# A change to a kernel

A Trainium2 kernel in raw Bass. Each change is traced through the code before it is run; then its result is given, and at the end why.

## The inputs

From the reference program:

~~~python
D_MODEL = 1024
BATCH = 1
SEQ = 1024
DEPTH = 1
DEC_BATCH = 8
DEC_SEQ = 4
PAST_LEN = 1024
PAGE_SIZE = 128
MIX_WIDTH = D_MODEL
GLA_WIDTH = MIX_WIDTH // 2
GLA_HEADS = 4
GLA_DV = GLA_WIDTH // GLA_HEADS
GLA_DK = GLA_DV // 2
GLA_KEY = GLA_HEADS * GLA_DK
GLA_GATE_RANK = 16
GLA_GATE_TAU = 16.0
GLA_CHUNK = 64
DSA_WIDTH = MIX_WIDTH - GLA_WIDTH
DSA_HEADS = 8
DSA_HEAD_DIM = DSA_WIDTH // DSA_HEADS
DSA_KV_HEADS = 2
DSA_KV_WIDTH = DSA_KV_HEADS * DSA_HEAD_DIM
IDX_HEADS = 4
IDX_DIM = 64
TOPK_MAX = 256
Q_BLOCK = 128
N_GROUPS = 4
EXPERTS_PER_GROUP = 4
N_EXPERTS = N_GROUPS * EXPERTS_PER_GROUP
TOP_K_IN_GROUP = 2
D_EXPERT = 256
EPS = 1e-6
IN_SIZES = (GLA_KEY, GLA_KEY, GLA_WIDTH, GLA_GATE_RANK, GLA_WIDTH,
            DSA_WIDTH, DSA_KV_WIDTH, DSA_KV_WIDTH, IDX_HEADS * IDX_DIM, IDX_DIM, IDX_HEADS)
IN_TOTAL = sum(IN_SIZES)
kernel_name = "hymba_gla_dsa_hmoe_adaln_step"
_gather_rows = jax.vmap(lambda a, i: a[i])
~~~

The reference program's inputs, by name, type and shape:

~~~text
x_prompt: float32 [1, 1024, 1024]
x_sample: float32 [8, 4, 1024]
cache_k: float32 [1, 80, 128, 2, 64]
cache_v: float32 [1, 80, 128, 2, 64]
cache_idx_k: float32 [1, 80, 128, 64]
state_gla: float32 [1, 8, 4, 64, 128]
page_table: int32 [8, 8]
c_prompt: float32 [1, 1024]
c_sample: float32 [8, 1024]
w_ada: float32 [1, 1024, 6144]
b_ada: float32 [1, 6144]
norm1_g: float32 [1, 1024]
w_in: float32 [1, 1024, 2644]
w_gla_gate2: float32 [1, 16, 256]
b_gla_gate: float32 [1, 256]
gla_norm_g: float32 [1, 128]
w_out: float32 [1, 1024, 1024]
norm2_g: float32 [1, 1024]
w_route_group: float32 [1, 1024, 4]
b_route_group: float32 [1, 4]
w_route_expert: float32 [1, 1024, 16]
b_route_expert: float32 [1, 16]
w_exp_gate: float32 [1, 16, 1024, 256]
w_exp_up: float32 [1, 16, 1024, 256]
w_exp_down: float32 [1, 16, 256, 1024]
final_norm_g: float32 [1024]
~~~

## The kernel

This version passes the check below. Parts that the changes do not touch are left out, as marked.

~~~python
from contextlib import ExitStack
import numpy as np
import concourse.bass as bass
from concourse import mybir
F32 = mybir.dt.float32
F16 = mybir.dt.float16
BF16 = mybir.dt.bfloat16
U16 = mybir.dt.uint16
I32 = mybir.dt.int32
ALU = mybir.AluOpType
ACT = mybir.ActivationFunctionType
AX = mybir.AxisListType
P = 128
D = 1024
KT = D // P
SEQ = 1024
NSEQ = 8
DT = 4
NS = NSEQ * DT
NT = SEQ // P
TILES = NT + 1
TOK = SEQ + NS
# ... lines 23 to 35 left out
NE, EG, DE = 16, 4, 256
BLOCKS = (2 * TOK - NE) // P + NE
SLOTS = BLOCKS * P
# ... lines 39 to 46 left out
W_SLOTS, W_SLOT = 3, 6144
def rows(i):
    return P if i < NT else NS
def cols(i):
    return slice(i * P, i * P + rows(i))
TOKEN_CHUNKS = [(0, 512), (512, 512), (1024, NS)]
def constants():
    s, t = np.arange(P)[:, None], np.arange(P)[None, :]
    n = np.arange(NS)
    same = n[:, None] // DT == n[None, :] // DT
    parts = {
# ... lines 58 to 61 left out
        "ones": np.ones((P, P)),
        "samp_rows": np.concatenate([(s == DT * (4 * half + t // 32) + t % DT) for half in range(2)], axis=1),
        "sel4": (s % NS == np.arange(NS)[None, :]),
        "samp_s_le_t": np.pad(same & (n[:, None] <= n[None, :]), ((0, P - NS), (0, 0))),
        "samp_hidden": np.pad(BIG * ~(same & (n[None, :] <= n[:, None])), ((0, P - NS), (0, 0))),
        "seq_row": np.pad(n[:, None] // DT == np.arange(NSEQ)[None, :], ((0, P - NS), (0, 0))),
        "seq_col": np.broadcast_to((n[None, :] // DT == np.arange(NSEQ)[:, None]).reshape(1, -1), (P, NSEQ * NS)),
# ... lines 69 to 74 stand in the diff
        "place_no": np.broadcast_to(np.arange(P)[None, :], (P, P)),
        "is_token": P * np.arange(TILES)[None, :] + s < TOK,
        "first": np.broadcast_to(np.arange(EG, 0, -1)[None, :], (P, EG)),
        "low_bits": np.broadcast_to([2.0 ** (LOW_BITS - 1 - i) for i in range(LOW_BITS)], (P, LOW_BITS)),
        "eps": np.full((P, 1), EPS),
        "one": np.ones((P, 1)),
    }
    place, at = {}, 0
# ... lines 83 to 85 left out
    table = np.concatenate([np.asarray(a, np.float32) for a in parts.values()], axis=1)
    bits = np.broadcast_to(np.array([1 << (30 - i) for i in range(HIGH_BITS)] + [P - 1], np.int32), (P, HIGH_BITS + 1))
    return np.ascontiguousarray(table), place, np.ascontiguousarray(bits)
def projections():
# ... lines 90 to 92 left out
    first = len(jobs)
# ... lines 94 to 102 left out
    return jobs, first, second, third
# ... lines 104 to 106 left out
        self.engine, self.sem, self.n = engine, sem, 0
    def did(self, instruction):
        instruction.then_inc(self.sem, 1)
        self.n += 1
        return self.n
    def wait(self, n=None):
        self.engine.wait_ge(self.sem, self.n if n is None else n)
def hybrid_decoder_step(nc, place, a, a_out):
    jobs, first_gla, first_gr, first_dq = projections()
    n_jobs = len(jobs)
# ... lines 117 to 123 stand in the diff
        def sem(name):
            return ctx.enter_context(nc.semaphore(name))
        def sems(name, n):
            return [sem(f"{name}{i}") for i in range(n)]
        n_const = sum(w for _, w in place.values())
        const = sb("const", [P, n_const])
        def K(name, r=P):
            at, w = place[name]
            return const[0:r, at:at + w]
        bits = sb("bits", [P, HIGH_BITS + 1], I32)
        pages = sb("pages", [1, NSEQ * PAGES], I32)
# ... lines 135 to 146 left out
        REP, HT, W, KS, G = 0, 7168, 15616, 23808, 38208
        END = G + 10944
        mem = sb("mem", [P, END])
        def at(offset, *shape, r=P):
            n = int(np.prod(shape))
            assert offset + n <= END
            v = mem[0:r, offset:offset + n]
            if len(shape) == 1:
                return v
            names = "abcd"[:len(shape)]
            return v.rearrange(f"p ({' '.join(names)}) -> p {' '.join(names)}",
                               **{names[i]: shape[i] for i in range(1, len(shape))})
# ... lines 159 to 162 left out
        h_t = at(HT, KT, TOK)
        w_dsa = at(W, KT, 580)
        x_in = [at(REP + i * D if i < 7 else W + 5120 + (i - 7) * D, D) for i in range(TILES)]
        w_slot = [at(W, KT, 512), at(W + 4096, KT, 512)]
        dkv = at(KS, TILES, 256)
        dk_t = at(KS + 2304, TOK)
        ik_t = at(KS + 3360, TOK)
        iq_t = at(KS + 4416, 2, TOK)
        ik_rows = at(KS + 6528, TILES, HD)
        glr_t = at(KS + 7104, TOK, r=16)
# ... lines 173 to 208 left out
        psum = ctx.enter_context(nc.psum_tensor("psum", [P, 8, 512], F32))
# ... lines 210 to 274 left out
        w_out = at(W, KT, D)
        gate_a = at(REP, 2, D)
        shift2 = at(REP + 2048, 2, D)
        gain2 = at(REP + 4096, 2, D)
        norm2 = at(REP + 6144, D)
        x1 = at(KS, TILES, D)
        x_again = at(G, 2, D)
        h2 = at(G + 2048, 2, D)
        h2_t = at(G + 4096, 2, KT, P)
        h2_sq = at(G + 6144, D)
        R0 = KS + TILES * D
# ... lines 286 to 301 left out
        ended = at(R0 + 1344, BLOCKS, NE)
        expert_f = at(R0 + 1856, BLOCKS)
        slot_i = sb("slot_i", [P, 2 * TILES], I32)
        expert_i = sb("expert_i", [1, BLOCKS], I32)
        w_at_i = sb("w_at_i", [1, BLOCKS], I32)
        is_new_i = sb("is_new_i", [1, BLOCKS], I32)
        slot_low = at(G + 4096, 2 * TILES, P)
        slot_block = at(G + 6400, 2 * TILES, BLOCKS)
        pair_low = at(R0 + 1888, 2 * TILES)
        pair_block = at(R0 + 1906, 2 * TILES)
        w_at_f = at(R0 + 1924, BLOCKS)
        assert R0 + 1924 + BLOCKS <= G
        low_i = sb("low_i", [P, 2 * TILES], I32)
        ids_i = sb("ids_i", [P, BLOCKS], I32)
        W_DOWN = 2 * KT * DE
        gate_up_at = lambda off: mem[:, bass.ds(off, W_DOWN)].rearrange("p (n k f) -> p n k f", n=2, k=KT)
        down_at = lambda off: mem[:, bass.ds(off + W_DOWN, 2 * D)].rearrange("p (m d) -> p m d", m=2)
        E0 = W_SLOT * W_SLOTS
        x_slot = at(E0, 2, D)
# ... lines 321 to 323 left out
        hid = at(G + 512, 2, DE)
        hid_t = at(G + 1024, 2, 2, P)
        y_rows = at(G + 1536, 2, D)
        y_a = at(0, TILES, D)
        y_b = at(TILES * D, TILES, D)
        assert 2 * TILES * D <= KS
# ... lines 330 to 336 stand in the diff
        top_t = sb("top_t", [P, 7], I32)
        top_try = sb("top_try", [P, 7], I32)
        top_keep = sb("top_keep", [P, 7], I32)
        top_keep_f = sb("top_keep_f", [P, 7])
        top_low = sb("top_low", [P, 7])
# ... lines 342 to 375 left out
        s_mix_g = sem("s_mix_g")
        s_rep2_loaded = sem("s_rep2_loaded")
        s_dq_samp = sem("s_dq_samp")
        s_slots_known = sem("s_slots_known")
        s_ids_known = sem("s_ids_known")
# ... lines 381 to 386 stand in the diff
        s_state_mid = sem("s_state_mid")
        s_o = sem("s_o")
        s_kv = sem("s_kv")
        s_mix_g_turned = sem("s_mix_g_turned")
        s_k_seq_t = sem("s_k_seq_t")
# ... lines 392 to 430 left out
        s_ys = sems("s_y_stored", 2)
# ... lines 432 to 436 left out
        s_yp = sems("s_y_of_tiles", (TILES + 1) // 2)
# ... lines 438 to 444 left out
        turns = [(k, slot, b) for k, (pair, n) in enumerate(groups) for slot in range(2) for b in range(pair[slot] + 1)]
# ... lines 446 to 461 left out
        def load_pages(engine, b, found, name, to, loaded):
            cache = a[name][0]
            for p, page in enumerate(found[b]):
                rows_of_page = cache[bass.ds(page, 1)]
                rows_of_page = rows_of_page.rearrange("a p d -> (a p) d" if len(rows_of_page.shape) == 3 else "a p n d -> (a p) (n d)")
                engine.dma_start(to[:, b % RING, p, :], rows_of_page).then_inc(loaded[b % RING], 16)
        @block.sync
        def _(sp):
# ... lines 470 to 487 left out
            def load_x(k):
                if k % 2 == 0 and k // 2 < TILES // 3:
                    for i in range(3 * (k // 2), 3 * (k // 2) + 3):
                        sp.dma_start(x_in[i][0:rows(i), :], x_dram(i)).then_inc(s_x[k // 2], 16)
# ... lines 492 to 546 left out
            for i in range(TILES):
# ... lines 548 to 551 left out
                sp.dma_start(x_again[0:rows(i), i % 2, :], x_dram(i)).then_inc(s_x[i % 2], 16)
            we = {n: a[n][0] for n in ("w_exp_gate", "w_exp_up", "w_exp_down")}
            def load_gate_up(j, e, to, needed):
                for n, name in enumerate(("w_exp_gate", "w_exp_up")):
                    sp.dma_start(gate_up_at(to)[:, n], we[name][bass.ds(e, 1)].rearrange("e (p k) f -> (e p) k f", k=KT),
                                 **needed).then_inc(s_ew[j % W_SLOTS], 16)
            def load_down(j, e, to, needed):
                sp.dma_start(down_at(to), we["w_exp_down"][bass.ds(e, 1)].rearrange("e (p c) d -> (e p) c d", c=2),
# ... lines 560 to 565 left out
            for j in range(1, BLOCKS):
                e = sp.value_load(expert_i[0:1, j:j + 1], min_val=0, max_val=NE - 1)
                to = sp.value_load(w_at_i[0:1, j:j + 1], min_val=0, max_val=W_SLOT * (W_SLOTS - 1))
                is_new = sp.value_load(is_new_i[0:1, j:j + 1], min_val=0, max_val=1)
                if j >= W_SLOTS:
                    sp.wait_ge(s_gate_up, j - W_SLOTS + 1)
                load_gate_up(j, e, to, {"cond": is_new})
# ... lines 573 to 578 stand in the diff
                sp.dma_start(y, y_b[0:rows(i), i, :]).then_inc(s_yout, 16)
            sp.wait_ge(s_yout, 16 * TILES)
        @block.gpsimd
        def _(pool):
            own = Own(pool, s_own_pool)
            def rep_rows(dst, chunk, loaded):
                c = slice(chunk * D, (chunk + 1) * D)
                pool.dma_start(dst[:, 0, :], m_dram[0:1, c].to_broadcast([P, D])).then_inc(loaded, 16)
# ... lines 587 to 597 left out
            pool.tensor_scalar(iw_sel, K("sel4"), iw_col[:, 0:1], None, ALU.mult).then_inc(s_iw_sel, 1)
# ... lines 599 to 616 left out
            own.did(pool.memset(reset16[:, SEQ:TOK:DT], 0.0))
# ... lines 618 to 620 left out
            own.did(pool.tensor_copy(score[0], K("future")))
            pool.tensor_copy(score[1][:, P:2 * P], K("future"))
# ... lines 623 to 625 left out
            for j in range(2):
                pool.tensor_tensor(q_own[:, :, j, :], gq_t[:, j, SEQ:TOK].unsqueeze(1).to_broadcast([P, NSEQ, NS]),
                                   K("seq_col").rearrange("p (b t) -> p b t", b=NSEQ), ALU.mult)
            pool.wait_ge(s_gla_k_kept, TILES)
            for b in range(NSEQ):
                last = pool.tensor_scalar(k_own[:, b, :], k_rows[0:NS, NT % 2, :, :].rearrange("p j c -> p (j c)"),
                                          K("seq_row", NS)[:, b:b + 1], None, ALU.mult)
# ... lines 633 to 647 left out
            for n in range(2):
                for g in range(GQ):
                    head = (n * GQ + g) * DT
                    last = pool.tensor_copy(dq_samp[n * HD:(n + 1) * HD, :, head:head + DT],
                                            dq_t[n * HD:(n + 1) * HD, g, SEQ:TOK].rearrange("p (b t) -> p b t", t=DT))
# ... lines 653 to 663 left out
            pool.dma_start(norm2, a["norm2_g"].to_broadcast([P, D])).then_inc(s_rep2_loaded, 16)
            for i in range(TILES):
                pool.wait_ge(s_h2, i + 1)
                pool.dma_start(h2_dram[i * P:i * P + rows(i), :], h2[0:rows(i), i % 2, :]).then_inc(s_h2d[i % 2], 16)
# ... lines 668 to 670 left out
            def gather_x(j):
                pool.indirect_dma_start(x_slot[:, j % 2, :], None, h2_dram, bass.IndirectOffsetOnAxis(ids_i[:, j:j + 1], axis=0)).then_inc(s_xs[j % 2], 16)
# ... lines 673 to 676 left out
            pool.dma_start(final_g, a["final_norm_g"].unsqueeze(0).to_broadcast([P, D])).then_inc(s_tailw, 16)
            GATHERED_BEFORE = 2
            for j in range(BLOCKS + GATHERED_BEFORE):
                if j + GATHERED_BEFORE < BLOCKS:
                    pool.wait_ge(s_x_slot_turned, j + 1)
                    gather_x(j + GATHERED_BEFORE)
# ... lines 683 to 696 stand in the diff
        def _(pe):
            ident = K("ident")
            own = Own(pe, s_own_pe)
            pe.wait_ge(s_const, 48)
            pe.wait_ge(s_csig, 1)
# ... lines 702 to 705 left out
            def ada_products(ring, n_pass, k):
# ... lines 707 to 709 left out
                for c in range(4):
                    w = ring[slot][0:P if k < KT else 1, c * ADA_C:(c + 1) * ADA_C]
                    x = c_t[:, k, :] if k < KT else K("ones", 1)[:, 0:QUAD]
                    mm = pe.matmul(psum[QUAD * c:QUAD * (c + 1), 2, :], x, w, start=(k == 0), stop=(k == KT))
                mm.then_inc(s_ada_used, 1)
            def turn_x_tile(i):
# ... lines 716 to 718 left out
                for k in range(KT):
                    t = pe.transpose(psum[:, (0 if i % 2 else 6) + k // 4, (k % 4) * rows(i):(k % 4 + 1) * rows(i)],
                                     x_in[i][0:rows(i), k * P:(k + 1) * P], ident[0:rows(i), 0:rows(i)])
# ... lines 722 to 730 left out
            def project(n):
                kind, i, c = jobs[n]
# ... lines 733 to 735 left out
                if kind in ("tm_dsa", "gv", "gr"):
                    if n == 0:
                        pe.wait_ge(s_w_dsa, 16)
                    if kind == "tm_dsa":
                        pe.wait_ge(s_h_t, 2)
                    if kind == "gv" and i == 0:
                        pe.wait_ge(s_w[1], 16)
                    if kind == "gr" and i == 0:
                        pe.wait_ge(s_w[0], W_LOADED[0])
                    parts = {"tm_dsa": [(w_dsa, 0, 256, 0), (w_dsa, C_IK - C_DKV, HD + GQ, 256)],
                             "gv": [(w_slot[1], 0, 512, 0)], "gr": [(w_slot[0], 0, 512, 0)]}[kind]
                    for w, c0, width, to in parts:
                        for k in range(KT):
                            mm = pe.matmul(bank[0:rows(i), to:to + width], h_t[:, k, cols(i)], w[:, k, c0:c0 + width],
                                           start=(k == 0), stop=(k == KT - 1))
                elif kind == "iq_samp":
                    for h in range(GQ):
                        for k in range(KT):
                            mm = pe.matmul(bank[0:HD, h * NS:(h + 1) * NS],
                                           w_dsa[:, k, C_IQ - C_DKV + h * HD:C_IQ - C_DKV + (h + 1) * HD],
                                           h_t[:, k, SEQ:TOK], start=(k == 0), stop=(k == KT - 1))
# ... lines 757 to 828 left out
            pe.matmul(psum[:, 6, 0:NS], iq_samp, ik_t[0:HD, SEQ:TOK], start=True, stop=True).then_inc(s_ixs, 1)
# ... lines 830 to 1008 left out
            for m, (k, slot, b) in enumerate(turns):
# ... lines 1010 to 1021 left out
            def out_project(i):
                r = rows(i)
# ... lines 1024 to 1030 left out
            def route(i):
                r = rows(i)
# ... lines 1033 to 1038 left out
            def logits(i):
                r = rows(i)
# ... lines 1041 to 1056 left out
            pe.matmul(psum[:, 0, 0:TILES * NE], K("s_lt_t"), flat, start=True, stop=False)
            for d in range(1, TILES):
                pe.matmul(psum[:, 0, d * NE:TILES * NE], K("ones"), flat[:, 0:(TILES - d) * NE], start=False, stop=(d == TILES - 1))
            for i in range(TILES):
                mm = pe.matmul(psum[:, 1, 0:NE], K("ones"), routed[:, i, :], start=(i == 0), stop=(i == TILES - 1))
            mm.then_inc(s_ranks, 1)
            pe.wait_ge(s_slots_marked, 1)
            for m in range(2 * TILES):
# ... lines 1065 to 1071 stand in the diff
            def turn_x(j, u, occurrence, first=False):
                pe.wait_ge(s_xs[u], 16 * (occurrence + 1))
                if not first:
                    pe.wait_ge(s_x_slot_t, j)
                for k in range(KT):
                    t = pe.transpose(psum[:, k // 4, (k % 4) * P:(k % 4 + 1) * P], x_slot[:, u, k:D:KT], ident)
# ... lines 1078 to 1110 left out
            turn_x(0, 0, 0, first=True)
            pe.wait_ge(s_experts_known, 1)
            w_at = [0] * BLOCKS
            for j in range(BLOCKS):
                w_at[j] = weights_of(j)
                gate_up(j, w_at[j])
                if j + 1 < BLOCKS:
# ... lines 1118 to 1121 left out
            down(BLOCKS - 1, w_at[BLOCKS - 1])
        @block.scalar
        def _(act):
            own = Own(act, s_own_act)
            copy = ACT.Copy
# ... lines 1127 to 1130 left out
            act.activation(norm1_t[:, :], c_turned[:, :, 1 + NSEQ], copy)
            act.wait_ge(s_ss, 1)
            act.activation(c_t[:, :, 0:1 + NSEQ], c_turned[:, :, 0:1 + NSEQ], copy).then_inc(s_ct, 1)
            def keep_ada(n_pass, m):
# ... lines 1135 to 1137 left out
                act.activation(m, psum[:, 2, :], copy).then_inc(s_ada_m, 1)
# ... lines 1139 to 1156 left out
            def keep(n):
                kind, i, c = jobs[n]
# ... lines 1159 to 1191 left out
            def keep_keys(i):
# ... lines 1193 to 1195 left out
                act.activation(ik_t[:, cols(i)], psum[:, 2 + i % 2, P:P + r], copy).then_inc(s_k_t, 1)
# ... lines 1197 to 1211 left out
            for b in range(NSEQ):
                if b >= 2:
                    act.wait_ge(s_iks_used, b - 1)
                for c in range(2):
                    act.wait_ge(s_ikp_used, 2 * b + c + 1)
                    act.activation(ik_seq_t[:, b % 2, c * 512:(c + 1) * 512], psum[0:HD, 6 + c, :], copy).then_inc(s_iks_t, 1)
            act.wait_ge(s_iks_used, NSEQ)
            act.wait_ge(s_ix_sum, n)
            act.activation(ik_cols.rearrange("p (c n) -> p c n", c=2), psum[:, 0:2, :], copy).then_inc(s_iks_t, 1)
# ... lines 1221 to 1234 left out
            act.activation(tmp_t, tmp_t, ACT.Ln, bias=K("one")).then_inc(s_gate_act, 1)
# ... lines 1236 to 1252 left out
            def rstd_gla(i):
                r = rows(i)
                own.wait(squared[i])
                act.activation(rstd_g[0:r, i, :], ss_g[0:r, i, :], ACT.Sqrt, scale=1.0 / DV, bias=K("eps", r)).then_inc(s_rstd_g, 1)
            for c in range(TILES):
# ... lines 1258 to 1261 left out
                act.activation(k_rows[0:r, c % 2, :, :], psum[0:r, 4, 0:2 * P].rearrange("p (j k) -> p j k", j=2), copy).then_inc(s_gla_k_kept, 1)
# ... lines 1263 to 1270 left out
                act.activation(gv[0:r, c, :], psum[0:r, 5 + c % 2, :], copy).then_inc(s_o_kept, 1)
# ... lines 1272 to 1278 left out
            for b in range(NSEQ):
# ... lines 1280 to 1283 left out
                act.activation(k_seq_t[:, b % SET, :].rearrange("p (c n) -> p c n", c=2), turned, copy).then_inc(s_k_seq_t, 1)
            def keep_mix_g(i):
                r = rows(i)
                act.wait_ge(s_mix_g_turned, i + 1)
                act.activation(mix_t[:, 0:4, cols(i)], psum[:, 2 + i % 2, 0:4 * r].rearrange("p (k t) -> p k t", k=4), copy).then_inc(s_mix_g_t, 1)
# ... lines 1289 to 1298 left out
            for half in range(2):
                act.wait_ge(s_p_samp_turned, half + 1)
                act.activation(p_samp_t[:, half, 0:PAGES, :].rearrange("p (c k) r -> p c (k r)", c=2), psum[:, 4 + 2 * half:6 + 2 * half, :], copy)
                act.activation(p_samp_t[0:NS, half, PAGES, :], psum[0:NS, 2 + half, 0:P], copy).then_inc(s_p_samp_t, 1)
            act.wait_ge(s_p_inv, 1)
            for half in range(2):
                act.wait_ge(s_o_samp, half + 1)
                act.activation(o_samp[:, half, :], psum[:, 4 + 2 * half, 0:P], copy, scale=p_sum[:, 2 * half:2 * half + 1]).then_inc(s_o_samp_rows, 1)
            for half in range(2):
                act.wait_ge(s_v_pages_used, half + 1)
                for n in range(2):
                    of_head = psum[n * HD:(n + 1) * HD, 5 + 2 * half, 0:P].rearrange("p (b n g t) -> p n g b t", b=SET, n=2, g=GQ)[:, n]
                    at_tokens = slice(SEQ + half * SET * DT, SEQ + (half + 1) * SET * DT)
                    for g in range(GQ):
                        kept = act.activation(mix_t[n * HD:(n + 1) * HD, 4 + g, at_tokens].rearrange("p (b t) -> p b t", t=DT), of_head[:, g], copy)
# ... lines 1314 to 1320 left out
            def keep_turned(m):
# ... lines 1322 to 1324 left out
                act.activation(prob_t[:, m % 3, :], psum[:, 4 + m % 2, :], copy).then_inc(s_turn_kept, 1)
            def keep_o(k, slot):
                (pair, n), half = groups[k], slice(groups[k][1] * HD, (groups[k][1] + 1) * HD)
                act.wait_ge(s_weighed, GROUP_BLOCKS * k + (pair[0] + 1 if slot == 0 else GROUP_BLOCKS))
                act.activation(mix_t[half, 4:8, cols(pair[slot])],
                               psum[half, 6 + slot, :].rearrange("p (g t) -> p g t", g=GQ), copy).then_inc(s_o_prompt, 1)
            KEPT_AFTER = 2
            o_after = {GROUP_BLOCKS * k + (pair[0] if slot == 0 else GROUP_BLOCKS - 1) + KEPT_AFTER: (k, slot)
                       for k, (pair, n) in enumerate(groups) for slot in range(2)}
            for u in range(PER_GROUP):
                exponent(u)
            for m, (k, slot, b) in enumerate(turns):
# ... lines 1337 to 1345 left out
            def square2(i):
                r = rows(i)
                act.wait_ge(s_x1, i + 1)
                n = own.did(act.activation(h2_sq[0:r, :], x1[0:r, i, :], ACT.Square, accum_out=ss[0:r, i:i + 1]))
                own.wait(n)
                act.activation(rstd[0:r, i:i + 1], ss[0:r, i:i + 1], ACT.Sqrt, scale=1.0 / D, bias=K("eps", r)).then_inc(s_rstd2, 1)
            def keep_h2(i):
                r = rows(i)
# ... lines 1354 to 1356 left out
                act.activation(h2_t[:, i % 2, :, 0:r].rearrange("p (c k) t -> p c k t", c=2),
                               psum[:, 4:6, 0:4 * r].rearrange("p c (k t) -> p c k t", k=4), copy).then_inc(s_h2_t, 1)
            def keep_logits(i):
                r = rows(i)
                act.wait_ge(s_logits, i + 1)
                act.activation(logit[0:r, i, :], psum[0:r, 6, 0:20], copy).then_inc(s_logits_kept, 1)
# ... lines 1363 to 1367 left out
                if 2 <= i <= TILES + 1:
                    keep_h2(i - 2)
            act.wait_ge(s_groups_centred, 1)
            act.activation(grp, grp, ACT.Exp)
            act.activation(le, le, ACT.Exp).then_inc(s_route_exp, 1)
# ... lines 1373 to 1378 stand in the diff
                if j >= 2:
                    act.wait_ge(s_gate_up, j - 1)
                act.activation(x_slot_t[:, j % 2, :, :].rearrange("p (c k) t -> p c (k t)", c=2), psum[:, 0:2, :], copy).then_inc(s_x_slot_t, 1)
            keep_x(0)
            for j in range(BLOCKS):
# ... lines 1384 to 1388 left out
                if j + 1 < BLOCKS:
# ... lines 1390 to 1393 left out
                act.activation(hid_t[:, u, :, :], psum[:, 4 + u, 0:2 * P].rearrange("p (m t) -> p m t", m=2), copy).then_inc(s_hid_t, 1)
            for i in range(TILES):
                r = rows(i)
                act.wait_ge(s_y_sum, i + 1)
                n = own.did(act.activation(y_sq[0:r, :], x1[0:r, i, :], ACT.Square, accum_out=y_ss[0:r, i:i + 1]))
                own.wait(n)
                act.activation(y_rstd[0:r, i:i + 1], y_ss[0:r, i:i + 1], ACT.Sqrt, scale=1.0 / D, bias=K("eps", r)).then_inc(s_y_rstd, 1)
        @block.vector
        def _(dve):
# ... lines 1403 to 1405 left out
            def keep_x_t(i):
                dve.wait_ge(s_x_turned, i + 1)
                bank = 0 if i % 2 else 6
                dve.tensor_copy(h_t[:, :, cols(i)].rearrange("p (c k) t -> p c k t", c=2),
                                psum[:, bank:bank + 2, 0:4 * rows(i)].rearrange("p c (k t) -> p c k t", k=4)).then_inc(s_x_t, 1)
            for i in range(TILES):
                dve.wait_ge(s_rstd, i // 3 + 1)
                x = x_in[i][0:rows(i), :]
                dve.tensor_scalar(x, x, rstd[0:rows(i), i:i + 1], None, ALU.mult).then_inc(s_x_scaled, 1)
# ... lines 1415 to 1420 left out
            for c in range(2):
                at_c = slice(4 * c, 4 * c + 4)
                own.did(dve.tensor_copy(shift1_t[:, at_c, :], m1[:, c]))
                own.did(dve.scalar_tensor_tensor(gain1_t[:, at_c, :], m1[:, 2 + c], 1.0, norm1_t[:, at_c].unsqueeze(2).to_broadcast([P, 4, 1 + NSEQ]),
                                                 ALU.add, ALU.mult))
# ... lines 1426 to 1428 left out
            for k in range(MOD_DVE):
                last = own.did(dve.tensor_scalar(h_t[:, k, 0:SEQ], h_t[:, k, 0:SEQ], gain1_t[:, k, 0:1], shift1_t[:, k, 0:1], ALU.mult, ALU.add))
            samp = h_t[:, :, SEQ:TOK].rearrange("p k (s t) -> p k s t", t=DT)
# ... lines 1432 to 1434 left out
            dve.tensor_tensor(samp, samp, of_seq(shift1_t), ALU.add).then_inc(s_h_t, 1)
            n = 0
            for job, (i, s0, width) in enumerate(INDEX_JOBS):
                to = score[i][:, s0:s0 + width]
# ... lines 1439 to 1449 left out
                if s0 + width == P * (i + 1):
                    dve.wait_ge(s_ix_sum, n)
                    dve.tensor_tensor(score[i][:, i * P:], score[i][:, i * P:], K("future"), ALU.subtract).then_inc(s_score, 1)
# ... lines 1453 to 1486 left out
            dve.tensor_tensor(score[NT][0:NS, PAST:LS], psum[0:NS, 7, 0:NS], K("samp_hidden", NS), ALU.subtract).then_inc(s_score, 1)
# ... lines 1488 to 1495 left out
            def count_halves(base, values, cuts):
                for j, (i, r, width) in enumerate(rowsets):
                    if j >= 2:
                        dve.wait_ge(s_top, base + j - 1)
                    dve.tensor_scalar(marks[0:r, j % 2, 0:width].bitcast(values[j].dtype), values[j], cuts[0:r, j:j + 1], None,
                                      ALU.is_ge, ALU.add, accum_out=top_count[0:r, j:j + 1]).then_inc(s_top, 1)
            steps = n_sets + 5
            dve.tensor_copy(top_try[:, :], top_t[:, :]).then_inc(s_top, 1)
            with dve.Fori(0, HIGH_BITS) as bit:
                dve.wait_ge(s_top, bit * steps + 1)
                dve.tensor_tensor(top_try[:, :], top_t[:, :], bits[:, bass.ds(bit, 1)].to_broadcast([P, n_sets]), ALU.bitwise_or).then_inc(s_top, 1)
# ... lines 1507 to 1535 left out
            def seek_low(first, last):
                with dve.Fori(first, last) as bit:
# ... lines 1538 to 1540 left out
                    dve.tensor_tensor(top_try_low[:, :], top_low[:, :], low_bit, ALU.add).then_inc(s_top, 1)
# ... lines 1542 to 1548 left out
                    dve.tensor_tensor(top_low[:, :], top_low[:, :], top_keep_f[:, :], ALU.add).then_inc(s_top, 1)
# ... lines 1550 to 1585 left out
            for c in range(TILES):
# ... lines 1587 to 1590 left out
                if c < NT:
                    dve.tensor_tensor(attn_g[:, c % 2, :, :], psum[:, 2 + c % 2, :].rearrange("p (h t) -> p h t", h=H_GLA),
                                      K("s_le_t").unsqueeze(1).to_broadcast([P, H_GLA, P]), ALU.mult).then_inc(s_attn_masked, 1)
# ... lines 1594 to 1597 left out
                else:
                    dve.tensor_tensor(attn_samp.rearrange("p (h t) -> p h t", h=H_GLA),
                                      psum[0:NS, 2 + c % 2, 0:H_GLA * NS].rearrange("p (h t) -> p h t", h=H_GLA),
                                      K("samp_s_le_t", NS).unsqueeze(1).to_broadcast([NS, H_GLA, NS]), ALU.mult).then_inc(s_attn_masked, 1)
# ... lines 1602 to 1604 left out
                if c < NT:
# ... lines 1606 to 1608 left out
                    dve.tensor_tensor(state, state, state_new, ALU.add).then_inc(s_state, 1)
# ... lines 1610 to 1636 left out
            for j, (i, r, width) in enumerate(rowsets):
# ... lines 1638 to 1649 left out
                dve.tensor_scalar(x, mark, -BIG, BIG, ALU.mult, ALU.add).then_inc(s_masks, 1)
# ... lines 1651 to 1694 left out
            def gate_add(i):
# ... lines 1696 to 1702 left out
                dve.tensor_tensor(x1[0:r, i, :], x1[0:r, i, :], x_again[0:r, i % 2, :], ALU.add).then_inc(s_x1, 1)
            def modulate(i):
# ... lines 1705 to 1712 left out
                dve.tensor_tensor(h2[0:r, i % 2, :], h2[0:r, i % 2, :], shift2[0:r, g, :], ALU.add).then_inc(s_h2, 1)
# ... lines 1714 to 1718 left out
            def step(instruction):
                own.did(instruction)
                own.wait()
            def over(x, *shape):
                for _ in range(len(shape) + 1 - len(x.shape)):
                    x = x.unsqueeze(len(x.shape))
                return x.to_broadcast([P, *shape])
            def first_largest(x, to):
                step(dve.tensor_reduce(col9[:, 0, :], x, AX.X, ALU.max))
                step(dve.tensor_tensor(to, x, over(col9[:, 0, :], TILES, EG), ALU.is_equal))
                step(dve.tensor_tensor(to, to, K("first").unsqueeze(1).to_broadcast([P, TILES, EG]), ALU.mult))
                step(dve.tensor_reduce(col9[:, 0, :], to, AX.X, ALU.max))
                step(dve.tensor_tensor(to, to, over(col9[:, 0, :], TILES, EG), ALU.is_equal))
            dve.wait_ge(s_logits_kept, TILES)
            dve.wait_ge(s_w_route_loaded, 64)
            step(dve.tensor_tensor(logit, logit, b_route.unsqueeze(1).to_broadcast([P, TILES, 20]), ALU.add))
            step(dve.tensor_reduce(col9[:, 1, :], logit[:, :, 0:EG], AX.X, ALU.max))
            step(dve.tensor_tensor(grp, logit[:, :, 0:EG], over(col9[:, 1, :], TILES, EG), ALU.subtract))
            first_largest(grp, g_hot)
            step(dve.tensor_tensor(pick.rearrange("p i (g e) -> p i g e", g=N_GROUPS), logit[:, :, N_GROUPS:].rearrange("p i (g e) -> p i g e", g=N_GROUPS),
                                   over(g_hot, TILES, N_GROUPS, EG), ALU.mult))
            step(dve.tensor_reduce(le, pick.rearrange("p i (g e) -> p i e g", g=N_GROUPS), AX.X, ALU.add))
            step(dve.tensor_reduce(col9[:, 1, :], le, AX.X, ALU.max))
            dve.tensor_tensor(le, le, over(col9[:, 1, :], TILES, EG), ALU.subtract).then_inc(s_groups_centred, 1)
            dve.wait_ge(s_route_exp, 1)
            step(dve.tensor_reduce(col9[:, 1, :], grp, AX.X, ALU.add))
            first_largest(le, e_hot[:, 0])
            step(dve.scalar_tensor_tensor(pick[:, :, 0:EG], e_hot[:, 0], -2.0, le, ALU.mult, ALU.add))
            first_largest(pick[:, :, 0:EG], e_hot[:, 1])
            step(dve.tensor_tensor(pick[:, :, 0:EG], e_hot[:, 1], le, ALU.mult))
            step(dve.tensor_reduce(col9[:, 2, :], pick[:, :, 0:EG], AX.X, ALU.add))
            step(dve.scalar_tensor_tensor(col9[:, 3, :], col9[:, 2, :], 1.0, col9[:, 1, :], ALU.add, ALU.mult))
            step(dve.reciprocal(w_pair[:, 0, :], col9[:, 3, :]))
            step(dve.tensor_tensor(w_pair[:, 1, :], w_pair[:, 0, :], col9[:, 2, :], ALU.mult))
            for n in range(2):
                step(dve.tensor_tensor(hot[:, n].rearrange("p i (g e) -> p i g e", g=N_GROUPS), over(g_hot, TILES, N_GROUPS, EG),
                                       e_hot[:, n].unsqueeze(2).to_broadcast([P, TILES, N_GROUPS, EG]), ALU.mult))
            step(dve.tensor_tensor(routed, hot[:, 0], hot[:, 1], ALU.add))
            dve.tensor_tensor(routed, routed, over(K("is_token"), TILES, NE), ALU.mult).then_inc(s_routed, 1)
            dve.wait_ge(s_ranks, 1)
            step(dve.tensor_copy(count_e, psum[:, 1, 0:NE]))
            step(dve.tensor_tensor(n_full, over(count_e, NE, TILES), K("full_before").unsqueeze(1).to_broadcast([P, NE, TILES]), ALU.is_gt))
            step(dve.tensor_reduce(blocks_of, n_full, AX.X, ALU.add))
            step(dve.tensor_tensor_scan(blocks_end, K("ones")[:, 0:NE], blocks_of, 0.0, ALU.mult, ALU.add))
            step(dve.tensor_tensor(blocks_of, blocks_end, blocks_of, ALU.subtract))
            step(dve.tensor_scalar(blocks_of, blocks_of, float(P), None, ALU.mult))
            step(dve.tensor_tensor(slot_f, psum[:, 0, 0:TILES * NE].rearrange("p (i e) -> p i e", e=NE), blocks_of.unsqueeze(1).to_broadcast([P, TILES, NE]), ALU.add))
            for n in range(2):
                step(dve.tensor_tensor(pick, hot[:, n], slot_f, ALU.mult))
                step(dve.tensor_reduce(slot_pair[:, n, :], pick, AX.X, ALU.add))
            dve.tensor_copy(slot_i[:, :], slot_pair.rearrange("p n i -> p (n i)")).then_inc(s_slots_known, 1)
            dve.wait_ge(s_slots_known, 1)
            step(dve.tensor_tensor(low_i[:, :], slot_i[:, :], bits[:, HIGH_BITS:HIGH_BITS + 1].to_broadcast([P, 2 * TILES]), ALU.bitwise_and))
# ... lines 1772 to 1774 left out
            for m in range(2 * TILES):
                own.did(dve.tensor_scalar(slot_low[:, m, :], K("place_no"), pair_low[:, m:m + 1], None, ALU.is_equal))
            own.wait()
            step(dve.tensor_tensor(slot_block, K("block_no").unsqueeze(1).to_broadcast([P, 2 * TILES, BLOCKS]),
                                   over(pair_block, 2 * TILES, BLOCKS), ALU.is_equal))
            per_pair = lambda x: x.rearrange("p (n i) j -> p n i j", n=2)
            of_token = lambda name: K(name).unsqueeze(1).unsqueeze(3).to_broadcast([P, 2, TILES, BLOCKS])
            dve.tensor_tensor(per_pair(slot_token), per_pair(slot_block), of_token("token_no"), ALU.mult).then_inc(s_slots_marked, 1)
            step(dve.tensor_tensor(ended, over(K("block_no"), BLOCKS, NE), blocks_end.unsqueeze(1).to_broadcast([P, BLOCKS, NE]), ALU.is_ge))
            step(dve.tensor_reduce(expert_f, ended, AX.X, ALU.add))
            step(dve.tensor_scalar(expert_f, expert_f, float(NE - 1), None, ALU.min))
            own.did(dve.tensor_copy(expert_i[:, :], expert_f[0:1, :]))
            own.did(dve.memset(is_new_i[:, 0:1], 0))
            own.did(dve.tensor_tensor(is_new_i[:, 1:], expert_f[0:1, 1:], expert_f[0:1, 0:BLOCKS - 1], ALU.subtract))
# ... lines 1789 to 1794 stand in the diff
            def keep_y(j):
                u = j % 2
                dve.wait_ge(s_down, j + 1)
                if j >= 2:
# ... lines 1799 to 1804 stand in the diff
                                                          halves_of(gate_m[:, 0, :]), ALU.mult, ALU.mult)))
                dve.scalar_tensor_tensor(halves_of(y_rows[:, u, :]), psum[:, 6:8, :], weight_of[:, 1, j:j + 1],
                                         halves_of(y_rows[:, u, :]), ALU.mult, ALU.add).then_inc(s_y_rows, 1)
            for j in range(BLOCKS):
                u = j % 2
                dve.wait_ge(s_silu_g, j + 1)
                if j >= 2:
                    dve.wait_ge(s_hid_turned, j - 1)
                dve.tensor_tensor(hid[:, u, :], psum[:, 2 + u, DE:2 * DE], silu_g[:, u, :], ALU.mult).then_inc(s_hid, 1)
                if j >= 1:
                    keep_y(j - 1)
            keep_y(BLOCKS - 1)
# ... lines 1817 to 1828 stand in the diff
                if i + 1 < TILES:
                    add_pair(i + 1)
                r = rows(i)
                dve.wait_ge(s_y_rstd, i + 1)
                own.wait(own.did(dve.reciprocal(y_rstd[0:r, i:i + 1], y_rstd[0:r, i:i + 1])))
                dve.scalar_tensor_tensor(y_b[0:r, i, :], x1[0:r, i, :], y_rstd[0:r, i:i + 1], final_g[0:r, :],
# ... lines 1835 to 1839 left out
OUTPUTS = {
    "y_prompt": (1, SEQ, D), "y_sample": (NSEQ, DT, D),
# ... lines 1842 to 1846 left out
def kernel(**inputs):
# ... lines 1848 to 1851 left out
    arrays = {f"in_{n}": np.ascontiguousarray(inputs[n]) for n in INPUTS}
    arrays["in_const"], arrays["in_bits"] = table, bits
    a = {n[3:]: nc.dram_tensor(n, x.shape, mybir.dt.from_np(x.dtype), kind="ExternalInput").ap() for n, x in arrays.items()}
    out = {n: nc.dram_tensor(f"out_{n}", shape, F32, kind="ExternalOutput").ap() for n, shape in OUTPUTS.items()}
# ... lines 1856 to 1858 left out
~~~

## The check

Each version is built for the chip and then run in the instruction-level simulator with its race detector on. The run must end, and the outputs must be finite and agree with the reference within bounds. A version can fail by a data race, a semaphore race, a deadlock, NaN or inf, wrong values, a read of memory that it has not written, or a refusal by the build. The simulator fills memory that was never written with NaN and refuses most reads of bytes that still belong to an earlier tile.

## Change 1, to the kernel above

~~~diff
--- before.py
+++ after.py
@@ -69,6 +69,9 @@
         "full_before": np.broadcast_to((P * np.arange(TILES) - (np.arange(TILES) == 0))[None, :], (P, TILES)),
         "slot_step": np.broadcast_to(W_SLOT * np.append(np.diff(np.arange(NE) % W_SLOTS), 0)[None, :], (P, NE)),
         "block_no": np.broadcast_to(np.arange(BLOCKS)[None, :], (P, BLOCKS)),
+        "row_no": np.concatenate([(1 + (n * TILES + np.arange(TILES)[None, :]) * P + s) * (P * np.arange(TILES)[None, :] + s < TOK)
+                                  for n in range(2)], axis=1),
+        "spare_row": 1 + 2 * TILES * P + s,
         "token_no": (P * np.arange(TILES)[None, :] + s) * (P * np.arange(TILES)[None, :] + s < TOK),
         "is_prompt": np.broadcast_to(np.arange(TILES)[None, :] < NT, (P, TILES)),
         "is_samp": (np.arange(TILES)[None, :] == NT) & (s < NS),
@@ -117,7 +120,7 @@
     job_of = {j: n for n, j in enumerate(jobs)}
     m_dram = nc.dram_tensor("adaln_rows", (1 + NSEQ, 6 * D), F32, kind="Internal").ap()
     h2_dram = nc.dram_tensor("h2_rows", (TOK, D), F32, kind="Internal").ap()
-    y_of_slot = nc.dram_tensor("y_of_slot", (SLOTS, D), F32, kind="Internal").ap()
+    y_of_token = nc.dram_tensor("y_of_token", (2 * TILES * P + P, D), F32, kind="Internal").ap()
     with ExitStack() as ctx:
         def sb(name, shape, dt=F32):
             return ctx.enter_context(nc.sbuf_tensor(name, shape, dt))
@@ -330,7 +333,11 @@
         slot_token = at(G + 6976, 2 * TILES, BLOCKS)
         slot_prompt = at(G + 7680, 2 * TILES, BLOCKS)
         slot_samp = at(G + 8256, 2 * TILES, BLOCKS)
+        slot_row = at(G + 8832, 2 * TILES, BLOCKS)
         weight_of = at(G + 10752, 2, BLOCKS)
+        row_of = at(G + 10848, BLOCKS)
+        row_spare = at(G + 10880, BLOCKS)
+        row_i = at(G + 10912, BLOCKS).bitcast(I32)
         gate_m = at(G + 7680, 2, D)
         final_g = at(G + 9728, D)
         y_sq = at(G + 3584, D)
@@ -381,6 +388,8 @@
         s_x_slot_turned = sem("s_x_slot_turned")
         s_y_rows = sem("s_y_rows")
         s_y_sum = sem("s_y_sum")
+        s_y_half = sem("s_y_half_sum")
+        s_rows_known = sem("s_rows_known")
         s_attn_masked = sem("s_attn_masked")
         s_attn = sem("s_attn")
         s_gla_k_turned = sem("s_gla_k_turned")
@@ -573,6 +582,12 @@
                 if j >= W_SLOTS:
                     sp.wait_ge(s_down, j - W_SLOTS + 1)
                 load_down(j, e, to, {"cond": is_new})
+            for u in range(2):
+                sp.wait_ge(s_ys[u], 16 * (BLOCKS // 2))
+            for i in range(TILES):
+                for n, y in enumerate((y_a, y_b)):
+                    first = (n * TILES + i) * P
+                    sp.dma_start(y[0:rows(i), i, :], y_of_token[first:first + rows(i), :]).then_inc(s_yp[(i + 1) // 2], 16)
             for i in range(TILES):
                 sp.wait_ge(s_y_ready, i + 1)
                 y = rows_of(a_out["y_sample"]) if i == NT else a_out["y_prompt"][0, i * P:(i + 1) * P, :]
@@ -683,14 +698,17 @@
                 if j >= GATHERED_BEFORE:
                     stored = j - GATHERED_BEFORE
                     pool.wait_ge(s_y_rows, stored + 1)
-                    pool.dma_start(y_of_slot[stored * P:(stored + 1) * P, :], y_rows[:, stored % 2, :]).then_inc(s_ys[stored % 2], 16)
-            pool.wait_ge(s_ys[0], 16 * (BLOCKS // 2))
-            pool.wait_ge(s_ys[1], 16 * (BLOCKS // 2))
+                    if stored == 0:
+                        pool.wait_ge(s_rows_known, 1)
+                    pool.indirect_dma_start(y_of_token, bass.IndirectOffsetOnAxis(row_i[:, stored:stored + 1], axis=0),
+                                            y_rows[:, stored % 2, :], None).then_inc(s_ys[stored % 2], 16)
             for i in range(TILES):
                 r = rows(i)
-                for n, y in enumerate((y_a, y_b)):
-                    at_pair = slot_i[0:r, n * TILES + i:n * TILES + i + 1]
-                    pool.indirect_dma_start(y[0:r, i, :], None, y_of_slot, bass.IndirectOffsetOnAxis(at_pair, axis=0)).then_inc(s_yp[(i + 1) // 2], 16)
+                pool.wait_ge(s_yp[(i + 1) // 2], 64 if i else 32)
+                if i == NT:
+                    pool.tensor_tensor(y_a[0:r, i, :], y_a[0:r, i, :], y_b[0:r, i, :], ALU.add).then_inc(s_y_half, 1)
+                else:
+                    pool.tensor_tensor(x1[0:r, i, :], x1[0:r, i, :], y_a[0:r, i, :], ALU.add).then_inc(s_y_half, 1)
             pool.wait_ge(s_out_a, 16 * 6)
             pool.wait_ge(s_states_out, 64)
         @block.tensor
@@ -1065,7 +1083,7 @@
                 mm = pe.matmul(psum[:, 2, 0:BLOCKS], slot_low[:, m, :], slot_token[:, m, :], start=(m == 0), stop=(m == 2 * TILES - 1))
             mm.then_inc(s_ids_turned, 1)
             pe.wait_ge(s_slots_marked, 2)
-            for of_slot, to in ((slot_prompt, 3), (slot_samp, 4)):
+            for of_slot, to in ((slot_prompt, 3), (slot_samp, 4), (slot_row, 5)):
                 for m in range(2 * TILES):
                     mm = pe.matmul(psum[:, to, 0:BLOCKS], slot_low[:, m, :], of_slot[:, m, :], start=(m == 0), stop=(m == 2 * TILES - 1))
             mm.then_inc(s_ids_turned, 1)
@@ -1373,6 +1391,7 @@
             act.wait_ge(s_ids_turned, 1)
             act.activation(ids_i[:, :], psum[:, 2, 0:BLOCKS], copy).then_inc(s_ids_known, 1)
             act.wait_ge(s_ids_turned, 2)
+            act.activation(row_of, psum[:, 5, 0:BLOCKS], copy)
             act.activation(weight_of, psum[:, 3:5, 0:BLOCKS], copy).then_inc(s_ids_known, 1)
             def keep_x(j):
                 act.wait_ge(s_x_slot_turned, j + 1)
@@ -1789,6 +1808,7 @@
             step(dve.tensor_tensor(ended, ended, K("slot_step").unsqueeze(1).to_broadcast([P, BLOCKS, NE]), ALU.mult))
             step(dve.tensor_reduce(w_at_f, ended, AX.X, ALU.add))
             dve.tensor_copy(w_at_i[:, :], w_at_f[0:1, :]).then_inc(s_experts_known, 1)
+            step(dve.tensor_tensor(slot_row, slot_block, over(K("row_no"), 2 * TILES, BLOCKS), ALU.mult))
             step(dve.tensor_tensor(slot_block, slot_block, over(w_pair.rearrange("p n i -> p (n i)"), 2 * TILES, BLOCKS), ALU.mult))
             step(dve.tensor_tensor(per_pair(slot_prompt), per_pair(slot_block), of_token("is_prompt"), ALU.mult))
             dve.tensor_tensor(per_pair(slot_samp), per_pair(slot_block), of_token("is_samp"), ALU.mult).then_inc(s_slots_marked, 1)
@@ -1799,6 +1819,9 @@
                     dve.wait_ge(s_ys[u], 16 * (j // 2))
                 if j == 0:
                     dve.wait_ge(s_ids_known, 2)
+                    step(dve.tensor_scalar(row_spare, row_of, 0.0, K("spare_row"), ALU.is_equal, ALU.mult))
+                    step(dve.tensor_tensor(row_of, row_of, row_spare, ALU.add))
+                    dve.tensor_scalar(row_i, row_of, -1.0, None, ALU.add).then_inc(s_rows_known, 1)
                     dve.wait_ge(s_tailw, 16 * 6)
                 halves_of = lambda x: x.rearrange("p (c d) -> p c d", c=2)
                 own.wait(own.did(dve.scalar_tensor_tensor(halves_of(y_rows[:, u, :]), psum[:, 6:8, :], weight_of[:, 0, j:j + 1],
@@ -1817,12 +1840,11 @@
             def add_pair(i):
                 r = rows(i)
                 dve.wait_ge(s_yp[(i + 1) // 2], 64 if i else 32)
-                y = y_a[0:r, i, :]
+                dve.wait_ge(s_y_half, i + 1)
+                y = y_b[0:r, i, :]
                 if i == NT:
-                    own.wait(own.did(dve.tensor_tensor(y, y, y_b[0:r, i, :], ALU.add)))
+                    y = y_a[0:r, i, :]
                     own.wait(own.did(dve.tensor_tensor(y, y, gate_m[0:r, 1, :], ALU.mult)))
-                else:
-                    own.wait(own.did(dve.tensor_tensor(x1[0:r, i, :], x1[0:r, i, :], y_b[0:r, i, :], ALU.add)))
                 dve.tensor_tensor(x1[0:r, i, :], x1[0:r, i, :], y, ALU.add).then_inc(s_y_sum, 1)
             add_pair(0)
             for i in range(TILES):
~~~

### Trace

1. The hunks in order:
   - New constants `row_no` [P,18] and `spare_row` [P,1].
   - DRAM `y_of_slot` becomes `y_of_token`, 2432 rows.
   - New buffers `slot_row`, `row_of`, `row_spare`, `row_i` in `mem`.
   - New semaphores `s_y_half`, `s_rows_known`.
   - SP waits on both `s_ys`, then loads `y_a`/`y_b` and increments `s_yp`.
   - Pool scatters `y_rows` by `row_i`. Its final gathers become adds on `x1` or `y_a`.
   - PE adds a product into PSUM bank 5, and ACT copies it to `row_of`.
   - DVE builds `slot_row` and `row_i`. `add_pair` is split with Pool.

2. Sizes. TOK = 1056, TILES = 9, BLOCKS = 2096//128 + 16 = 32. Each [18,32] buffer is 576 words. `slot_row` covers G+8832..9408, after `slot_samp` (8256..8832) and below `final_g` (9728). `weight_of` ends at 10816, `row_of` is 10848..10880, `row_spare` 10880..10912, and `row_i` 10912..10944, exactly END, so the assert holds. The constants grow by 19 words per partition, 76 bytes.

3. Does `gate_m` (G+7680..9728) overwrite `slot_row` too early? Its load sits in left-out lines. PE reads `slot_row` last in the tuple, before `mm.then_inc(s_ids_turned, 1)`, so a guard on count 2, or on ACT's later `s_ids_known`, covers it exactly as it covers `slot_samp`. The printed lines show no early overwrite.

4. Values of `slot_row`. `over(K("row_no"), 18, BLOCKS)` unsqueezes once to [P,18,1] and broadcasts. Pair m = n*9+i has value 1+m*128+s. For i = 8 and s ≥ 32 the mask gives 0. The step runs before `slot_block` is multiplied in place by the weights, and `step` waits for it. PE waits for `s_slots_marked` 2, whose second increment is later on DVE. Closed.

5. Bank 5. The last printed earlier reader is ACT's `keep_h2` on `psum[:, 4:6]`; the slots depend on `s_logits_kept` 9, so that read is long past. The next user is the `hid` transpose into `4 + u`, j = 1. It depends on `s_hid`, which depends on `s_silu_g` from ACT, issued after ACT's `row_of` copy. Banks 3, 4 and 5 each have their own start flag. No conflict.

6. Is `row_of` complete when DVE passes `s_ids_known` 2? The increment is on the following `weight_of` activation. The Trainium skill's TensorE page states ScalarE's queue is strict FIFO, and the increment belongs to the later engine instruction. That orders the copy before DVE's read.

7. Indices. Occupied slot: row_of = 1+m*128+s, `row_spare` = 0, result m*128+s. Empty slot: row_of = 0, `row_spare` = 2305+s, result 2304+s. The maximum is 2431, within 2432 rows. Values are small integers, exact in fp32 and in the int32 conversion. The two `step` calls close the DVE hazards, and `s_rows_known` is waited for before the first scatter. Inside one scatter, partition s has its own spare row, so no index repeats there.

8. Can two scatters write the same DRAM bytes? Empty slots at partition s in every block all use row 2304+s. Each expert can leave a partial last block, and the total used is at most 32 blocks; blocks past the last expert are wholly empty. Two adjacent blocks with an empty slot at the same s name the same row, for example two partial experts of one block each, both empty at s = 127.

9. What orders scatter j after scatter j−1? DVE's `keep_y(j)` runs `dve.wait_ge(s_ys[u], 16 * (j // 2))`.
   - j = 1: no such wait, since j < 2; scatter 0 may be in flight.
   - j = 2: waits `s_ys[0]` ≥ 16, scatter 0 only. Scatter 1 is on `s_ys[1]`.
   - j = 17: waits `s_ys[1]` ≥ 128, scatters 1 to 15. Scatter 16 is on `s_ys[0]`.
   - j = 31: waits `s_ys[1]` ≥ 240, up to scatter 29. Scatter 30 is free.

   Pool waits `s_y_rows` and `s_x_slot_turned`, neither being a completion of scatter j−1. Both scatters are on the Pool queue. The Trainium skill's DMA page says two DMAs on one engine or queue are not ordered in their writes and that the ordering is the completion semaphore. The old stores used disjoint ranges `stored * P`, so they needed no such order; the new ones share spare rows.

10. Would the count make such a pair certain? The 2112 pairs over 16 experts average 132 per expert. A used block count of at most 30 leaves blocks 30 and 31 empty in full, so all 128 spare rows are written by both. Even at 31 or 32 used blocks, at most 16 can be partial and the slack is 4096−2112 = 1984 slots, which makes adjacent partial blocks very likely. The spare rows are never loaded, so no output value is affected; the unordered write pair remains.

11. Final loads. SP waits for 256 on both `s_ys`, 16 scatters each. This follows all `keep_y` and `down` reads of the weight slots under `y_a`/`y_b` (0..18432). Every loaded row m*128..+rows(i) belongs to real pairs and has been written. `s_yp[0]` gets 32 and the other four get 64, matching both waiters.

12. Pool adds. For i < 8 Pool does x1 += y_a, then DVE, after `s_y_half` i+1, does x1 += y_b. For i = 8 Pool sums into `y_a`, and DVE multiplies by `gate_m[:,1]` and adds. All operands are SBUF, legal for GpSimd. DVE overwrites `y_b[i]` with output only after those reads. The sums equal the old ones up to rounding order. Nothing here loops back on itself, so no deadlock appears.

13. Weighing. Indices, space, PSUM, values and waits all close. The remaining fault is write against write on spare rows 2304..2431 of `y_of_token` between neighbouring scatters on different `s_ys`. It does not harm values, so only the race detector would stop it. The uncertainty is whether the detector counts DMAs of one Pool queue as ordered. On the printed lines, the forecast is a data race in DRAM.

Verdict before the run: it fails with a data race (chance of passing: 42 in 100).

### Result

The version failed with a data race.

~~~text
RaceCondition: Single-core race (core 0)
WRITE(y_of_token) without proper synchronization with prior op WRITE(y_of_token) that updates s_y_stored1 to 48, but this WRITE only waited on s_y_stored1 >= 32. Both are SDMA packets (numbered per (queue, engine) ring, over the whole run, in the order their producers registered them): prior is packet #116 on SWDGE queue 0 (qPoolDynamic) engine 14; current is packet #118 on SWDGE queue 0 (qPoolDynamic) engine 14: same ring (engine 14), but no packet from #116 up to (not including) #118 carries DMB or WB, and a bit on the later packet itself orders nothing before it. Remedy: DMB or WB on the ea [cut]
Prior Instruction I-3484 :  PL DMACopy out=[dt.float32@y_of_token_set:[[1024, 2432], [1, 1024]]] in=[dt.float32@mem_set+40768:[[49152, 128], [1, 1024]], dt.int32@mem_set+49125:[[49152, 128], [1, 1]], R[Pool_last_index_3482]] queue=qPoolDynamic mode=Copy oob_is_err=True cce_op=AluOpType.bypass single_packet=False ant_dge_precooked=False  update:S[s_y_stored1]+=16
Current Instruction I-3492 :  PL DMACopy out=[dt.float32@y_of_token_set:[[1024, 2432], [1, 1024]]] in=[dt.float32@mem_set+39744:[[49152, 128], [1, 1024]], dt.int32@mem_set+49126:[[49152, 128], [1, 1]], R[Pool_last_index_3490]] queue=qPoolDynamic mode=Copy oob_is_err=True cce_op=AluOpType.bypass single_packet=False ant_dge_precooked=False  update:S[s_y_stored0]+=16
~~~

## Trying a fix

Step 9 found it: index columns 49125 and 49126 are `row_i` 5 and 6, base 49120. Scatter 5 raises `s_y_stored1` to 48; scatter 6 inherits only `keep_y(5)`'s wait for 32. Pool must await the preceding scatter; older ones are already awaited. The message's remedy is cut.

~~~diff
--- before.py
+++ after.py
@@ -701,4 +701,6 @@
                     if stored == 0:
                         pool.wait_ge(s_rows_known, 1)
+                    else:
+                        pool.wait_ge(s_ys[(stored - 1) % 2], 16 * ((stored + 1) // 2))
                     pool.indirect_dma_start(y_of_token, bass.IndirectOffsetOnAxis(row_i[:, stored:stored + 1], axis=0),
                                             y_rows[:, stored % 2, :], None).then_inc(s_ys[stored % 2], 16)
~~~

Before scatter 6 the new wait asks `s_ys[1]` for 48, and before scatter 31 it asks `s_ys[0]` for 256: always the full count of the scatter just before. That DMA is already issued on Pool, so no cycle arises, and the next increment of the same semaphore follows the wait. No buffer or semaphore is added. The remaining risk is a hidden fault in the final loads or the Pool adds, which the first run did not reach. Chance of passing: 87 in 100.

The patched version passed the check.

The patched version passed, though it was not run on a chip. The patch cures the fault: every scatter now follows the completion of the one before it. It gives up the overlap of neighbouring scatters, also where they share no spare row, and holds back Pool's next gather. "Pool must await the preceding scatter" is too strong: spare rows split by block parity, in `spare_row` and `y_of_token`, would also mend it.

## Why change 1 failed

The deciding rule is in the message and on the Trainium skill's DMA page: sharing a ring does not order two writes, but a wait for the full completion count does.

Before the change the stores wrote disjoint ranges from `stored * P`, so neighbours needed no order.

On a chip the values would survive. Real rows are unique, and the shared spare rows are never loaded, since SP reads only real-token rows after both semaphores reach 256. Chip behaviour is not run.

The trace in hindsight. The forecast was right. Steps 8 and 9 decided it, and they hold: the shared spare rows, and the alternating semaphores whose waits reach only the scatter two back.

The result settles step 13's doubt whether the detector treats DMAs of one Pool queue as ordered: for two writes it does not. Step 9 left scatter 1 unordered after scatter 0 too, yet the report came only later, which suggests that the rows actually written were compared. It does not settle step 10's estimate of which blocks share spare rows.

Step 3 rested on the left-out load of `gate_m`, and step 5 on printed bank users only. The patched version keeps those parts and met no fault there.

To carry over. When stores to disjoint ranges become scatters with a shared dump row, check that any two scatters which can write the same row are ordered, for example by a wait for the earlier one's full completion count, or give scatters that may be in flight together separate dump rows. Alternating semaphores that protect a two-slot source buffer order a scatter after the one two back, not after the one just before it.
